# A change to a kernel

A Trainium2 kernel in raw Bass. Each change is traced through the code before it is run; then its result is given, and at the end why.

## The inputs

From the reference program:

~~~python
D_MODEL = 1024
BATCH = 1
SEQ = 512
DEPTH = 1
MIX_WIDTH = D_MODEL
ATT_WIDTH = MIX_WIDTH // 2
RWKV_WIDTH = MIX_WIDTH - ATT_WIDTH
HD_ATT = 64
H_ATT = ATT_WIDTH // HD_ATT
HD_RWKV = 64
H_RWKV = RWKV_WIDTH // HD_RWKV
Q_LORA = 256
KV_LATENT = 128
IDX_HEADS = 8
IDX_DIM = 64
TOPK_MAX = 256
Q_BLOCK = 128
NUM_BUCKETS = 32
MAX_DISTANCE = 128
DECAY_LORA = 64
AAA_LORA = 64
GATE_LORA = 160
GN_EPS = 64e-5
ATT_COLS = Q_LORA + KV_LATENT + IDX_DIM + IDX_HEADS
RWKV_COLS = 3 * RWKV_WIDTH + DECAY_LORA + AAA_LORA + GATE_LORA
IN_COLS = ATT_COLS + RWKV_COLS
D_FF = -(-8 * D_MODEL // 768) * 256
NORM_EPS = 1e-6
DEPTH_2 = 2
CHUNK = 64
RMS_EPS = 1e-6
D_FF_2 = 2816
POOL_WINDOWS = (2, 4, 8, 16)
POOL_GROUP = D_MODEL // 8
POOL_WIDTH = POOL_GROUP * len(POOL_WINDOWS)
FOX_HEADS = 8
FOX_HEAD_DIM = D_MODEL // (2 * FOX_HEADS)
FOX_WIDTH = FOX_HEADS * FOX_HEAD_DIM
AB_IN = POOL_WIDTH + 3 * FOX_WIDTH + FOX_HEADS
AB_MIX = POOL_WIDTH + FOX_WIDTH
MLA_HEADS = 16
MLA_V = 64
def setup_inputs(seed=0):
    out = dict(first_inputs(seed))
    for name, value in second_inputs(seed + 1).items():
        if name != "x":
            out[name + "_2"] = value
    return out
def setup_inputs(seed=0):
    import zlib
    import numpy as np
    out = dict(_drawn_inputs(seed))
    spreads = {}
    factors = {'mix_post_norm': 2.98,
     'ffn_post_norm': 3.696,
     'q_norm': 4.289,
     'kv_norm': 4.446,
     'idx_k_norm': 4.831,
     'w_decay_up': 8.0,
     'a0': 3.581,
     'k_k': 8.0,
     'k_a': 3.007,
     'ln_x_gain': 4.314,
     'ln_x_bias': 8.0,
     'mla_q_norm_2': 8.0,
     'mla_kv_norm_2': 8.0}
    for name, (base, spread) in spreads.items():
        noise = np.random.default_rng([zlib.crc32(name.encode()), seed]).standard_normal(out[name].shape)
        drawn = base * np.exp(spread * noise) if base else spread * noise
        out[name] = __import__('jax').numpy.asarray(drawn.astype(out[name].dtype))
    for name, factor in factors.items():
        out[name] = (out[name] * factor).astype(out[name].dtype)
    return out
~~~

## The kernel

This version passes the check below. Parts that the changes do not touch are left out, as marked.

~~~python
import math
from contextlib import ExitStack
import numpy as np
import concourse.bass as bass
from concourse import mybir
F32 = mybir.dt.float32
F32R = mybir.dt.float32r
I32 = mybir.dt.int32
ALU = mybir.AluOpType
ACT = mybir.ActivationFunctionType
AX = mybir.AxisListType
P = 128
T = 512
D = 1024
KD = D // P
F = 2816
KF = F // P
HD = 64
TB = T // P
# ... lines 20 to 46 left out
    at, out = base, {}
# ... lines 48 to 64 left out
    def add(self, name, count, src, marks=2, split=True):
# ... lines 66 to 83 left out
class Core:
    def __init__(self, nc, ctx, io, plan):
        self.nc, self.ctx, self.io, self.plan = nc, ctx, io, plan
        sb = lambda name, shape, dt=F32: ctx.enter_context(nc.sbuf_tensor(name, shape, dt))
# ... lines 88 to 96 left out
        self.bank = [ctx.enter_context(nc.psum_tensor(f"bank{i}", [P, 512], F32)) for i in range(8)]
# ... lines 98 to 102 left out
    def k(self, name):
        a, b = CONST[name]
        return self.const[:, a:b]
# ... lines 106 to 122 left out
class SumOfSquares:
    def __init__(self, K, st, tag, src, dst, bank):
        self.K, self.src, self.dst, self.bank = K, src, dst, bank
        self.s_sq, self.s_add, self.s_sum = st.sems(f"{tag}_squared", f"{tag}_added", f"{tag}_summed")
# ... lines 127 to 138 left out
        K, d = self.K, self.dst
# ... lines 140 to 147 left out
        K = self.K
        K.nc.scalar.activation(K.warm[:, :], K.k("eps")[:, 0:1], ACT.Sqrt)
class Rstd:
    def __init__(self, K, st, tag, bank, out, width, sums=None):
        self.K, self.bank, self.out, self.width, self.sums = K, bank, out, width, sums
        self.col = st.sb(f"{tag}_root", [P, TB])
        self.value = K.bank[out][:, :]
        self.s_root, self.s_inv, self.s_out = st.sems(f"{tag}_root", f"{tag}_inverse", f"{tag}_spread")
    def root(self, act):
        K = self.K
        if self.sums:
            act.wait_ge(self.sums.s_sum, 1)
        K.nc.scalar.activation(self.col[:, :], K.bank[self.bank][:, 0:TB], ACT.Sqrt, bias=K.k("eps")[:, 0:1],
                               scale=1.0 / self.width).then_inc(self.s_root, 1)
# ... lines 162 to 165 left out
        K = self.K
# ... lines 167 to 173 left out
class Split:
    PERIOD = 12
    def __init__(self, K, st, norm=None):
        self.K, self.nc, self.norm = K, K.nc, norm
        if norm:
            self.s_h, = st.sems("normed")
# ... lines 180 to 187 left out
        self.s_hh, self.s_hl, self.s_hl2 = st.sems("feat_high", "feat_low_even", "feat_low_odd")
    def high(self, act, name, r, t=0, words=SLOT):
        K, s = self.K, self.K.plan.segments[name]
# ... lines 191 to 196 left out
        self.nc.scalar.copy(self.wh[:, n % 2, 0:words], K.ring[:, n % RING, 0:words]).then_inc(K.high_done, 1)
    def low(self, dve, name, r, t=0, words=SLOT):
        K, s = self.K, self.K.plan.segments[name]
# ... lines 200 to 203 left out
    def chunk(self, pe, name, r, width, t=0):
        K, s = self.K, self.K.plan.segments[name]
# ... lines 206 to 225 left out
    def features_scalar(self, act):
        K = self.K
        if self.norm:
            for k in range(KD):
                act.wait_ge(self.s_h, k + 1)
                self.nc.scalar.copy(self.hh[:, k, :], K.h[:, k, :]).then_inc(self.s_hh, 1)
    def normed_vector(self, dve):
        K, v = self.K, self.nc.vector
        gain, shift = self.norm
        dve.wait_ge(self.rstd.s_out, 1)
        for k in range(KD):
            ins = v.scalar_tensor_tensor(K.h[:, k, :], K.x[:, k, :], gain(k), self.rstd.value, ALU.mult, ALU.mult)
            if shift:
                dve.drain()
                ins = v.tensor_scalar(K.h[:, k, :], K.h[:, k, :], shift(k), None, ALU.add)
            ins.then_inc(self.s_h, 1)
# ... lines 242 to 261 left out
    def feature(self, pe, k, wait, cols=slice(0, T)):
# ... lines 263 to 266 left out
    last, n = None, 0
# ... lines 268 to 275 left out
        last = pe.matmul(out, al, bh, start=False, stop=stop and cur is None)
# ... lines 277 to 279 left out
        last = pe.matmul(out, a, b, start=start and n == 0, stop=stop and n == len(pairs) - 1)
    return last
def stage(K, name):
    st = ExitStack()
# ... lines 284 to 293 left out
    st.sem = sem
    st.sb = lambda n, shape, dt=F32: st.enter_context(nc.sbuf_tensor(f"{name}_{n}", shape, dt))
    st.sems = lambda *ns: [sem(n) for n in ns]
    return st
def start_stage(K, xin_rows):
    nc, io = K.nc, K.io
    with stage(K, "start") as st:
        rows = st.sb("rows", [P, 2, P])
        xin = st.sb("xin", [P, TB, D])
        s_const, s_x, s_zero, s_turned, s_copied = st.sems("const", "x", "zero", "turned", "copied")
        s_rows, st.n_rows = st.sems("rows_a", "rows_b"), [0, 0]
# ... lines 305 to 313 left out
        with nc.Block() as block:
# ... lines 315 to 328 left out
            def _(dve):
                nc.vector.memset(rows[:, :, :], 0.0).then_inc(s_zero, 1)
# ... lines 331 to 337 left out
            def _(pe):
                pe.wait_ge(s_const, 16)
                pe.wait_ge(s_rows[0], 16 * st.n_rows[0])
                pe.transpose(K.bank[0][:, 0:N_A], rows[0:N_A, 0, :], K.k("ident")[0:N_A, 0:N_A]).then_inc(s_turned, 1)
                pe.wait_ge(s_rows[1], 16 * st.n_rows[1])
                pe.transpose(K.bank[1][:, 0:N_B], rows[0:N_B, 1, :], K.k("ident")[0:N_B, 0:N_B]).then_inc(s_turned, 1)
                pe.wait_ge(s_x, 16 * TB)
# ... lines 345 to 373 left out
class Modulation:
    def __init__(self, K, st, name, first):
        self.K, self.nc, self.name, self.first = K, K.nc, name, first
        self.seg = K.plan.segments[name]
        self.row = st.sb("row", [1, 2, WC])
        self.s_silu, self.s_row, self.s_turned = st.sems("silu_c", "row_out", "row_turned")
# ... lines 380 to 388 left out
        K = self.K
# ... lines 390 to 407 left out
        K = self.K
        self.nc.scalar.activation(K.coef[:, 0:8], K.par[:, COL["c"]:COL["c"] + 8], ACT.Silu).then_inc(self.s_silu, 1)
    def scalar(self, act):
        K = self.K
# ... lines 412 to 416 left out
        K, v, mod, coef = self.K, self.nc.vector, self.K.mod, self.K.coef
# ... lines 418 to 454 left out
        K.sum_bank = nxt.bank
def norm_stage(K, name, jobs, carry=False, loads=None):
    nc = K.nc
    with stage(K, name) as st:
        sq = st.sb("sq", [P, sum(len(job[0]) for job in jobs), T])
        s_w, = st.sems("written")
        sums, rstds, at = [], [], 0
        for j, (tiles, width, _) in enumerate(jobs):
# ... lines 463 to 466 left out
        with nc.Block() as block:
# ... lines 468 to 472 left out
            def _(act):
# ... lines 474 to 478 left out
                if carry:
                    for k in range(KD):
                        act.wait_ge(s_w, k + 1)
# ... lines 482 to 496 left out
            def _(dve):
# ... lines 498 to 501 left out
                for r, (tiles, _, write) in zip(rstds, jobs):
                    dve.wait_ge(r.s_out, 1)
                    for i in range(len(tiles)):
                        write(i, r.value, dve).then_inc(s_w, 1)
# ... lines 506 to 513 left out
    norm_stage(K, name, [(tiles_of(K.h), D, write)], carry=True)
# ... lines 515 to 526 left out
def ffn_stage(K, name, residual, norm):
# ... lines 528 to 530 left out
    with stage(K, name) as st:
        S = Split(K, st, norm)
        ah, al = st.sb("act_hi", [P, 8, T], F32R), st.sb("act_lo", [P, 8, T], F32R)
        g, a = st.sb("silu", [P, 2, T]), st.sb("act", [P, 2, T])
        s_silu, s_act, s_al, s_free = st.sems("silu", "act", "act_low", "out_read")
# ... lines 536 to 659 left out
def linear_stage(K, name, tiles, banks=8, scalar=lambda t: t % 2 == 1, extra=None, src=None, norm=None, carry=False):
# ... lines 661 to 663 left out
    with stage(K, name) as st:
        S = Split(K, st, norm)
        s_v, s_s = st.sems("vector_out", "scalar_out")
        nxt = SumOfSquares(K, st, "next", tiles_of(K.x), tiles_of(K.h), 7) if carry else None
        mine = [scalar(t) for t in range(len(tiles))]
        if "sems" in extra:
            extra["sems"](st)
# ... lines 671 to 677 left out
        with nc.Block() as block:
# ... lines 679 to 698 left out
            def evacuate(e, side, split):
                for n, (seg, j, words, members) in enumerate(chunks):
# ... lines 701 to 703 left out
                    for t in members:
                        if mine[t] == side:
                            e.wait_ge(K.tiles_done, plan.tile(seg, j, tiles[t][2]))
                            shape = tiles[t][5]
                            ins = tiles[t][6](K.bank[t % banks][0:shape[0], 0:shape[1]], "scalar" if side else "vector")
                            ins.then_inc(s_s if side else s_v, 1)
# ... lines 710 to 746 left out
def feature_pairs(c0, rows=P):
    return lambda S, pe, w, wait: (((w[0][:, k, c0:c0 + rows], w[1][:, k, c0:c0 + rows]), S.feature(pe, k, wait))
                                   for k in range(KD))
def token_pairs(b):
    return lambda S, pe, w, wait: ((S.feature(pe, k, wait, slice(b * P, (b + 1) * P)), (w[0][:, k, :], w[1][:, k, :]))
# ... lines 752 to 758 left out
    tiles = [(name, n // 2, n % 2, WC, feature_pairs((n % 2) * P), (P, T), evac(n), SLOT) for n in range(KD)]
    if residual:
        linear_stage(K, name, tiles, banks=7, scalar=lambda t: False, src=y, carry=True)
    else:
        linear_stage(K, name, tiles, src=y)
def finish_stage(K):
    nc = K.nc
    with stage(K, "finish") as st:
        out = st.sb("out", [P, TB, D])
        s_h, s_t, s_cv, s_ca, s_d = st.sems("normed", "turned", "copied_vector", "copied_scalar", "stored")
        R = Rstd(K, st, "norm", K.sum_bank, 7, D)
        with nc.Block() as block:
            @block.scalar
            def _(act):
                R.root(act)
                for half in range(2):
                    act.wait_ge(s_t, 4 * half + 4)
                    for t in (1, 3):
                        nc.scalar.copy(out[:, t, half * 512:half * 512 + 512], K.bank[2 * t + half][:, :]).then_inc(s_ca, 1)
# ... lines 778 to 798 left out
            def _(sp):
# ... lines 800 to 804 left out
                sp.wait_ge(s_d, 16 * 2 * TB)
def in_proj_stage(K, M, norm):
# ... lines 807 to 809 left out
    def shifted(t, rows, mu, dst):
        def go(bank, engine):
            nc.vector.wait_ge(box["part_done"], t - 2)
            return nc.vector.scalar_tensor_tensor(dst, bank, K.coef[0:rows, 40 + mu:41 + mu],
                                                  box["part"][0:rows, t % 2, 0:T], ALU.mult, ALU.add)
        return go
    tiles = [("in_q", 0, m, WC, feature_pairs(m * P), (P, T), copier(nc, M.cq[:, m, :]), SLOT) for m in range(2)]
# ... lines 817 to 821 left out
    for n, (seg, m, width, rows, dst) in enumerate((("in_lora", 0, WC, P, M.wa), ("in_lora", 1, WC, P, M.g), ("in_lora2", 0, 32, 32, M.g2))):
        tiles.append((seg, 0, m, width, feature_pairs(m * P, rows), (rows, T), shifted(15 + n, rows, 12 + n, dst[0:rows, :]), KD * width))
        mus.append(12 + n)
    def sems(st):
        box["wik"], box["wiw"] = st.sb("wik", [P, KD, 2 * IDX_D]), st.sb("wiw", [P, KD, 8])
        box["part"] = st.sb("part", [P, 2, T + 1])
        box["w"], box["side"], box["part_done"], box["zero"] = st.sems("side_in", "side", "part", "zero")
        box["evac"] = None
# ... lines 830 to 833 left out
    def tensor(pe):
        pe.wait_ge(box["w"], 48)
        product(pe, K.bank[6][:, :], [(box["wik"][:, k, :], K.h[:, k, :]) for k in range(KD)]).then_inc(box["side"], 1)
        for b in range(TB):
# ... lines 838 to 844 left out
    def helper(e, t, bank):
        seg, j, m, _, _, shape, _, _ = tiles[t]
        if mus[t] is None:
# ... lines 848 to 860 left out
    linear_stage(K, "inproj", tiles, banks=6, scalar=lambda t: False,
                 extra={"sems": sems, "box": box, "sync": sync, "tensor": tensor, "before": before, "helper": helper, "vector": vector}, norm=norm)
# ... lines 863 to 872 left out
def dsa_prep_stage(K, A, M):
    nc, io = K.nc, K.io
    with stage(K, "dsaprep") as st:
# ... lines 876 to 880 left out
        far = nc.dram_tensor("bias_by_distance", (8, 640), F32, kind="Internal").ap()
        s_rev, s_far, s_sh, s_pe, s_ev = st.sems("rev", "far", "sh", "pe", "ev")
# ... lines 883 to 885 left out
        idt = K.k("ident")
        put([(K.bank[0][0:8, :], rb[:, :], bucket[:, 0:512])], lambda: nc.scalar.copy(rev[:, 0:512], K.bank[0][0:8, :]))
        put([(K.bank[1][0:8, 0:128], rb[:, :], bucket[:, 512:640])],
            lambda: nc.scalar.activation(rev[:, 512:640], K.bank[1][0:8, 0:128], ACT.Copy, bias=-BIG, scale=0.0))
        n_rev = len(steps)
        put([(K.bank[2][:, n * P:(n + 1) * P], wuk[:, n * P:(n + 1) * P], None) for n in range(4)],
            lambda: nc.scalar.copy(wukt[:, :, :].rearrange("p a b -> p (a b)"), K.bank[2][:, :]))
        n_ukt = len(steps)
        put([(K.bank[3][:, b * P:(b + 1) * P], M.ckv[:, b * P:(b + 1) * P], None) for b in range(4)],
            lambda: nc.scalar.copy(A.ckvt[:, :, :].rearrange("p a b -> p (a b)"), K.bank[3][:, :]))
        for n in range(4):
            b = (4 + n) % 8
            put([(K.bank[b][:, :], wuq[:, k, n * P:(n + 1) * P], M.cq[:, k, :]) for k in range(2)],
                lambda n=n, b=b: nc.scalar.copy(q[:, n, :], K.bank[b][:, :]))
        n_q = len(steps)
        for n in range(4):
            put([(K.bank[n][:, :], wiq[:, k, n * P:(n + 1) * P], M.cq[:, k, :]) for k in range(2)],
                lambda n=n: nc.scalar.copy(A.iq[:, n, :], K.bank[n][:, :]))
        for h in range(8):
            r, b = slice((h % 2) * 64, (h % 2) * 64 + 64), (4 + h) % 8
            put([(K.bank[b][:, :], wukt[r, h // 2, :], q[r, h // 2, :])],
                lambda h=h, b=b: nc.scalar.mul(A.qa[:, h, :], K.bank[b][:, :], HD ** -0.5))
        n_flip = len(steps)
        for h in range(8):
            b = (4 + h) % 8
            put([(K.bank[b][:, :], K.k("flip"), shifted[:, h, :])],
                lambda h=h, b=b: nc.scalar.copy(A.bias[:, h, :], K.bank[b][:, :]))
        with nc.Block() as block:
            @block.sync
            def _(sp):
                sp.wait_ge(s_ev, n_rev)
# ... lines 917 to 920 left out
            def _(pe):
                pe.wait_ge(K.dsa_bias_in, 32)
                for n, (mms, _) in enumerate(steps):
# ... lines 924 to 928 left out
                    if need > 0:
                        pe.wait_ge(s_ev, need)
                    for m, (out, a, b) in enumerate(mms):
                        if b is None:
# ... lines 933 to 935 left out
                    last.then_inc(s_pe, 1)
            @block.scalar
            def _(act):
                for n, (_, evac) in enumerate(steps):
                    act.wait_ge(s_pe, n + 1)
                    evac().then_inc(s_ev, 1)
def topk_stage(K, A, M):
    nc = K.nc
    with stage(K, "topk") as st:
# ... lines 945 to 947 left out
        s_pe, s_relu, s_acc, s_done, s_mask = st.sems("dots", "relu", "acc", "scored", "masked")
        mod = Modulation(K, st, "mod3", 24)
        with nc.Block() as block:
# ... lines 951 to 954 left out
            def _(pe):
                for i in range(1, TB):
                    n = (i + 1) * P
                    for h in range(8):
                        m = (i - 1) * 8 + h
                        r = slice((h % 2) * 64, (h % 2) * 64 + 64)
                        if m >= 4:
                            pe.wait_ge(s_relu, m - 3)
                        pe.matmul(K.bank[m % 4][:, 0:n], A.iq[r, h // 2, i * P:(i + 1) * P], M.ik[r, 0:n],
                                  start=True, stop=True).then_inc(s_pe, 1)
                mod.tensor(pe)
            @block.scalar
            def _(act):
                for m in range(24):
                    n = (m // 8 + 2) * P
                    act.wait_ge(s_pe, m + 1)
# ... lines 971 to 975 left out
            def _(pool):
                for i in range(1, TB):
# ... lines 978 to 982 left out
            def _(dve):
                for m in range(24):
# ... lines 985 to 988 left out
                    if h == 0:
                        ins = nc.vector.tensor_scalar(acc, relu[:, m % 2, 0:n], w, None, ALU.mult)
                    else:
                        ins = nc.vector.scalar_tensor_tensor(acc, relu[:, m % 2, 0:n], w, acc, ALU.mult, ALU.add)
                    ins.then_inc(s_acc, 1)
                    if h == 7:
                        dve.drain()
                        dve.sem_inc(s_done, 1)
                    else:
                        dve.drain()
                for i in range(1, TB):
                    n = (i + 1) * P
                    buf = sc[:, i - 1, 0:n]
                    dve.wait_ge(s_mask, i)
                    for _ in range(TOPK // 8):
                        nc.vector.max(top[:, :], buf)
                        dve.drain()
                        nc.vector.match_replace(buf, top[:, :], buf, TAKEN)
# ... lines 1007 to 1013 stand in the diff
    shared = vw == 64
    with stage(K, name) as st:
        S = st.sb("S", [P, 6, T])
        pt = st.sb("pt", [P, 4, T])
        bm = st.sb("bm", [P, 4, T]) if prep else None
        stat = st.sb("stat", [P, 3, 4, 2])
        s_score, s_bm, s_biased, s_exp, s_norm, s_turned, s_pt, s_pv, s_out = st.sems(
            "scored", "bias_made", "biased", "exp", "normed", "turned", "probs_out", "pv", "out")
        lo = lambda h: (h % 2) * 64 if shared else 0
        width = lambda n: (items[n][1] + 1) * P
        with nc.Block() as block:
            @block.sync
            def _(sp):
                pass
            @block.tensor
            def _(pe):
                for j in range(NP + 3):
                    if j < NP:
                        if j >= 2:
# ... lines 1033 to 1039 stand in the diff
                            if m >= 2:
                                pe.wait_ge(s_pt, m - 1)
                            for s in range(items[m][1] + 1):
                                last = pe.transpose(K.bank[4 + m % 2][:, s * P:(s + 1) * P], S[:, m % 6, s * P:(s + 1) * P], K.k("ident"))
                            last.then_inc(s_turned, 1)
                    if j >= 3:
                        g = j - 3
                        pe.wait_ge(s_pt, 2 * g + 2)
                        if g >= 2 if shared else g >= 1:
                            pe.wait_ge(s_out, g - 1 if shared else 2 * g)
                        pair = (2 * g, 2 * g + 1)
                        blocks = items[2 * g][1] + 1
                        if shared:
                            for s in range(blocks):
                                for m in pair:
                                    h = items[m][0]
                                    last = pe.matmul(K.bank[6 + g % 2][lo(h):lo(h) + vw, 0:P], v(h, s), pt[:, m % 4, s * P:(s + 1) * P],
                                                     start=s == 0, stop=s == blocks - 1)
                            last.then_inc(s_pv, 1)
                        else:
                            for m in pair:
                                product(pe, K.bank[6 + m % 2][:, 0:P], [(v(items[m][0], s), pt[:, m % 4, s * P:(s + 1) * P])
                                                                        for s in range(blocks)]).then_inc(s_pv, 1)
            @block.gpsimd
            def _(pool):
                if prep:
                    for n, (h, i) in enumerate(items):
                        if n >= 4:
                            pool.wait_ge(s_biased, n // 2 - 1)
                        prep(pool, bm[:, n % 4, 0:width(n)], h, i).then_inc(s_bm, 1)
            @block.vector
            def _(dve):
                for j in range(NP + 1):
                    if j < NP:
                        at = stat[:, j % 3]
                        for n in (2 * j, 2 * j + 1):
                            h, i = items[n]
                            w = width(n)
                            dve.wait_ge(s_score, n + 1)
                            if prep:
# ... lines 1080 to 1082 left out
                            table = bm[:, n % 4, 0:w] if prep else bias(h, i)
# ... lines 1084 to 1087 left out
                    if j >= 1:
                        g = j - 1
                        at = stat[:, g % 3]
                        dve.wait_ge(s_exp, 2 * g + 2)
                        nc.vector.reciprocal(at[:, 3, :], at[:, 2, :])
                        dve.drain()
                        for m in (2 * g, 2 * g + 1):
                            w = width(m)
                            nc.vector.tensor_scalar(S[:, m % 6, 0:w], S[:, m % 6, 0:w], at[:, 3, m % 2:m % 2 + 1], None, ALU.mult).then_inc(s_norm, 1)
            @block.scalar
            def _(act):
                for j in range(NP + 3):
                    if j < NP:
                        act.wait_ge(s_biased, j + 1)
                        at = stat[:, j % 3]
                        for n in (2 * j, 2 * j + 1):
                            w = width(n)
                            nc.scalar.activation(S[:, n % 6, 0:w], S[:, n % 6, 0:w], ACT.Exp, bias=at[:, 1, n % 2:n % 2 + 1], scale=1.0,
                                                 accum_out=at[:, 2, n % 2:n % 2 + 1]).then_inc(s_exp, 1)
                    if 2 <= j <= NP + 1:
                        for m in (2 * j - 4, 2 * j - 3):
                            w = width(m)
# ... lines 1110 to 1112 left out
                            nc.scalar.copy(pt[:, m % 4, 0:w], K.bank[4 + m % 2][:, 0:w]).then_inc(s_pt, 1)
                    if j >= 3:
                        g = j - 3
                        h, i = items[2 * g]
                        if shared:
                            act.wait_ge(s_pv, g + 1)
                            nc.scalar.copy(dest(h, i), K.bank[6 + g % 2][:, 0:P]).then_inc(s_out, 1)
                        else:
                            for m in (2 * g, 2 * g + 1):
                                h, i = items[m]
                                act.wait_ge(s_pv, m + 1)
                                nc.scalar.copy(dest(h, i), K.bank[6 + m % 2][:, 0:P]).then_inc(s_out, 1)
def value_stage(K, A, y):
    nc = K.nc
    with stage(K, "value") as st:
        s_pe, = st.sems("pe")
        with nc.Block() as block:
            @block.tensor
            def _(pe):
                for h in range(8):
                    pe.matmul(K.bank[h // 2][(h % 2) * 64:(h % 2) * 64 + 64, :], A.wuv[:, h, :], A.o[:, h, :],
                              start=True, stop=True).then_inc(s_pe, 1)
            @block.vector
            def _(dve):
                for n in range(4):
                    dve.wait_ge(s_pe, 2 * n + 2)
# ... lines 1139 to 1141 left out
def mixer1(K, norm):
    nc = K.nc
    with ExitStack() as st:
        sb = lambda n, shape: st.enter_context(nc.sbuf_tensor(n, shape, F32))
# ... lines 1146 to 1153 left out
        with ExitStack() as as_:
# ... lines 1155 to 1157 left out
            A.iq, A.ckvt, A.bias = ab("iq", [P, 4, T]), ab("ckvt", [P, TB, P]), ab("bias", [P, 8, T])
# ... lines 1159 to 1166 left out
            def prep(pool, out, h, i):
                w = (i + 1) * P
                table = A.bias[:, h, 384 - i * P:384 - i * P + w]
                if i == 0:
                    return nc.gpsimd.tensor_copy(out, table)
                return nc.gpsimd.tensor_tensor(out, table, A.mask[:, i - 1, 0:w], ALU.add)
            attention_stage(K, "dsa", 8, P, lambda h, i: A.qa[:, h, i * P:(i + 1) * P], lambda h, w: M.ckv[:, 0:w],
                            lambda h, s: A.ckvt[:, s, :], P, lambda h, i: A.o[:, h, i * P:(i + 1) * P], prep=prep)
            value_stage(K, A, y)
        out_stage(K, "out1", lambda k: y[:, k, :], False)
def rwkv_prep_stage(K, M, R, p):
# ... lines 1178 to 1182 left out
    with stage(K, f"rprep{p}") as st:
        s_w, s_lora, s_dots, s_sig, s_kk, s_sq, s_norm, s_root, s_l, s_exp, s_bd, s_zero = st.sems(
            "w", "lora", "dots", "sigmoid", "kk", "square", "norm", "root", "logs", "exp", "scaled", "zero")
        mod = Modulation(K, st, f"mod2_{p}", 16 + 2 * p)
        with nc.Block() as block:
            @block.sync
            def _(sp):
                if p == 0:
                    sp.dma_start(R.wl[0:64, :], io["w_decay_up"][0]).then_inc(s_w, 16)
                    sp.dma_start(R.wl[64:128, :], io["w_aaa_up"][0]).then_inc(s_w, 16)
                K.stream(sp, K.plan.end(f"mod2_{p}") + RING)
            @block.tensor
            def _(pe):
                if p == 0:
                    pe.wait_ge(s_w, 32)
# ... lines 1198 to 1204 left out
            def _(act):
# ... lines 1206 to 1210 left out
                nc.scalar.activation(lw, K.bank[0][:, :], ACT.Sigmoid, bias=K.p("w0", p)).then_inc(s_sig, 1)
                act.wait_ge(s_dots, 2)
                nc.scalar.activation(a, K.bank[1][:, :], ACT.Sigmoid, bias=K.p("a0", p)).then_inc(s_sig, 1)
# ... lines 1214 to 1218 left out
                nc.scalar.activation(eA, eA, ACT.Exp).then_inc(s_exp, 1)
                nc.scalar.activation(eN, L, ACT.Exp, scale=-1.0).then_inc(s_exp, 1)
                nc.scalar.activation(eC, eC, ACT.Exp).then_inc(s_exp, 1)
                nc.scalar.activation(R.eP[:, :], L, ACT.Exp).then_inc(s_exp, 1)
                mod.scalar(act)
            @block.gpsimd
            def _(pool):
# ... lines 1226 to 1230 left out
                for hh in range(2):
                    q = slice(64 * hh, 64 * hh + 64)
                    nc.gpsimd.tensor_copy(R.bd[q, 5, :, q], chunks(v)[q])
                pool.wait_ge(s_bd, 1)
                pool.wait_ge(s_exp, 3)
                for hh in range(2):
                    q = slice(64 * hh, 64 * hh + 64)
# ... lines 1238 to 1240 left out
            def _(dve):
# ... lines 1242 to 1266 left out
                dve.wait_ge(s_exp, 1)
                for n, (x, e) in enumerate(((kk, eA), (a, eN), (k, eN))):
                    if n == 1:
                        dve.wait_ge(s_exp, 2)
# ... lines 1271 to 1273 left out
                dve.wait_ge(s_exp, 4)
                nc.vector.tensor_tensor(R.rt[:, :], r, R.eP[:, :], ALU.mult)
                mod.vector(dve)
def rwkv_chunk_stage(K, R, p, yout):
# ... lines 1278 to 1281 left out
    with stage(K, f"rchunk{p}") as st:
# ... lines 1283 to 1287 left out
                st.sb(f"{n}{g}", [P, 4, P]) for n in ("at", "akt", "nt", "t", "tt", "x", "rbk"))
            G.append(B)
        S = st.sb("state", [P, 2, P])
        s_pe, s_dve, s_act, s_sp, s_sv = st.sems("products", "vector_out", "scalar_out", "state_product", "state")
# ... lines 1292 to 1296 left out
        def group_steps(g):
# ... lines 1298 to 1329 left out
            for m, (n, dst) in enumerate(turns):
                extra.append((g, turn(n, b0 + 3), [("act", lambda dst=dst: a.copy(flat(dst), bank(3)))]))
            extra.append((g, full(lambda c: bd(BD_K, c), lambda c: bd(BD_A, c), b0 + 3),
                [("dve", lambda: v.tensor_tensor(B.akt[:, :, :], bank3(3), wide(K.k("strict")), ALU.mult))]))
            up = K.k("upto").unsqueeze(1).broadcast_to([P, 8, C])
# ... lines 1335 to 1337 left out
            extra.append((g, full(sl(B.akt), sl(B.vt), b0 + 3), [("act", lambda: a.copy(flat(B.akt), bank(3)))]))
            for s in LEVELS[1:]:
# ... lines 1340 to 1345 left out
                ev = [("dve", lambda: v.tensor_tensor(B.TT[:, :, :], bank3(2), B.TT[:, :, :], ALU.add))]
                if not last:
                    mms = full(sl(B.TT), sl(B.X), b0 + 1) + mms
                    ev = [("dve", lambda: v.tensor_tensor(B.T[:, :, :], bank3(1), B.T[:, :, :], ALU.add))] + ev
# ... lines 1350 to 1353 left out
            put(full(sl(B.TT), sl(B.at), b0), [("act", lambda: a.copy(flat(B.X), bank(0)))])
            put(full(sl(B.TT), sl(B.akt), b0 + 1), [("act", lambda: a.copy(flat(B.T), bank(1)))])
# ... lines 1356 to 1365 left out
            put(full(sl(B.bht), sl(takv), b0, P, 0, (sl(B.kht), sl(B.vt))),
                [("act", lambda: a.copy(R.Z[:, 4 * g:4 * g + 4, :].rearrange("p a b -> p (a b)"), bank(0)))])
            put(full(sl(takv), rb, b0 + 1, C, 0, (sl(B.vt), rk)),
                [("act", lambda: a.copy(sp4(R.Y), bank3(1)[:, :, 0:C]))])
            return out
        one, two = group_steps(0), group_steps(1)
        for x, z in zip(one, two):
# ... lines 1373 to 1376 left out
        with nc.Block() as block:
# ... lines 1378 to 1381 left out
            def _(pe):
                for n, (g, mms, _) in enumerate(steps):
# ... lines 1384 to 1389 left out
                    for out, l, r, start, stop in mms:
                        if r is None:
# ... lines 1392 to 1394 left out
                    last.then_inc(s_pe, 1)
# ... lines 1396 to 1404 left out
            def _(dve):
                for n, (g, _, evacs) in enumerate(steps):
                    if n_dve[n]:
                        dve.wait_ge(s_pe, n + 1)
# ... lines 1409 to 1423 left out
            def _(act):
                for n, (g, _, evacs) in enumerate(steps):
                    if n_act[n]:
                        act.wait_ge(s_pe, n + 1)
# ... lines 1428 to 1430 left out
def rwkv_finish_stage(K, M, y):
    nc, io = K.nc, K.io
    with stage(K, "rfin") as st:
# ... lines 1434 to 1437 left out
        s_w, s_mean, s_yc, s_sq, s_var, s_root, s_rk, s_bonus, s_done = st.sems(
            "w", "mean", "centred", "square", "var", "root", "rk", "bonus", "done")
        with nc.Block() as block:
            @block.sync
            def _(sp):
                sp.dma_start(wg[:, :], io["w_gate_up"][0, 0:P, :]).then_inc(s_w, 16)
                sp.dma_start(wg2[:, :], io["w_gate_up"][0, P:P + 32, :]).then_inc(s_w, 16)
            @block.tensor
            def _(pe):
                pe.wait_ge(s_w, 32)
# ... lines 1448 to 1459 left out
            def _(act):
                for p in range(4):
# ... lines 1462 to 1467 left out
                    nc.scalar.activation(rs[:, p % 2, :], K.bank[4 * (p % 2) + 3][:, :], ACT.Sqrt, bias=K.k("eps")[:, 1:2],
# ... lines 1469 to 1489 left out
def rwkv(K, M, y):
    nc = K.nc
    with ExitStack() as st:
        sb = lambda n, shape: st.enter_context(nc.sbuf_tensor(n, shape, F32))
        R = Bag()
# ... lines 1495 to 1506 left out
def ab_in_stage(K, B, norm):
    nc, io = K.nc, K.io
    tiles = []
# ... lines 1510 to 1513 left out
    for j in range(2):
        for b in range(TB):
# ... lines 1516 to 1518 left out
    def sems(st):
        box["w"], box["pe"] = st.sems("wf", "f")
    def sync(sp):
        sp.dma_start(wf[:, :, :], io["ab_w_in_2"][0].rearrange("(k p) n -> p k n", p=P)[:, :, AB_F:AB_F + 8]).then_inc(box["w"], 16)
    def tensor(pe):
        pe.wait_ge(box["w"], 16)
        product(pe, K.bank[7][0:8, :], [(wf[:, k, :], K.h[:, k, :]) for k in range(KD)]).then_inc(box["pe"], 1)
    def vector(dve):
        dve.wait_ge(box["pe"], 1)
        nc.vector.tensor_scalar(B.z[:, :], K.bank[7][0:8, :], K.p("ab_b_forget_2")[0:8, :], None, ALU.add)
    linear_stage(K, "abin", tiles, banks=7, extra={"sems": sems, "sync": sync, "tensor": tensor, "vector": vector}, norm=norm)
def fox_prep_stage(K, B, y):
    nc, io = K.nc, K.io
    with stage(K, "foxprep") as st:
        e, l, one = st.sb("e", [8, T]), st.sb("l", [8, T]), st.sb("one", [8, T])
        inv = st.sb("inv", [P, 4, T])
# ... lines 1535 to 1542 stand in the diff
                for g in range(4):
                    sp.dma_start(inv[:, g, :], io["window"][g].partition_broadcast(P)).then_inc(s_w, 16)
                sp.dma_start(wp[:, :, :], io["pool_w_2"][0].rearrange("g k n -> k g n")).then_inc(s_w, 16)
            @block.gpsimd
            def _(pool):
                nc.gpsimd.memset(B.u[:, :, 0:PAD], 0.0)
                nc.gpsimd.memset(acc[:, :, 0:PAD], 0.0)
                pool.drain()
                pool.wait_ge(s_w, 80)
                for g in range(4):
                    cur = B.u[:, g, :]
                    for n in range(g + 1):
                        d = 1 << n
                        nc.gpsimd.tensor_tensor(acc[:, n % 2, PAD:], cur[:, PAD:], cur[:, PAD - d:T + PAD - d], ALU.add)
                        pool.drain()
                        cur = acc[:, n % 2, :]
                    nc.gpsimd.tensor_tensor(dif[:, g, :], cur[:, PAD:], inv[:, g, :], ALU.mult)
                    pool.drain()
                    nc.gpsimd.tensor_tensor(dif[:, g, :], dif[:, g, :], B.u[:, g, PAD:], ALU.subtract).then_inc(s_pool, 1)
            @block.scalar
            def _(act):
                act.wait_ge(s_z, 1)
# ... lines 1565 to 1579 stand in the diff
                nc.vector.tensor_scalar(e[:, :], e[:, :], 1.0, None, ALU.add).then_inc(s_e1, 1)
# ... lines 1581 to 1603 stand in the diff
def mixer2(K, norm):
    nc = K.nc
# ... lines 1606 to 1627 stand in the diff
MH = 16
TWO_PI_HI = 6.28125
TWO_PI_MID = float(np.float32(int((2 * math.pi - 6.28125) * 2 ** 20) / 2 ** 20))
TWO_PI_LO = 2 * math.pi - TWO_PI_HI - TWO_PI_MID
ROUND = 12582912.0
def mla_in_stage(K, B, norm):
    nc, io = K.nc, K.io
    w_in = io["mla_w_in_2"][0].rearrange("(k p) n -> p k n", p=P)
    tiles = [("mla_q", 0, m, WC, feature_pairs(m * P), (P, T), copier(nc, B.cq[:, m, :]), SLOT) for m in range(2)]
    tiles.append(("mla_kv", 0, 0, P, feature_pairs(0), (P, T), copier(nc, B.ckv[:, :]), KD * P))
    box = {}
    R = slice(64, 96)
    def sems(st):
        box["w"], box["pe"], box["pos"], box["ang"], box["sin"], box["rope"] = st.sems("wr", "rope", "pos", "angle", "sin", "rotated")
        box["wr"] = st.sb("wr", [P, KD, 2 * ROPE])
        box["pos_i"] = st.sb("pos_i", [P, T], I32)
        box["ang_t"], box["turn"] = st.sb("ang", [P, T]), st.sb("turn", [P, T])
# ... lines 1645 to 1684 left out
    linear_stage(K, "mlain", tiles, banks=4, scalar=lambda t: True,
                 extra={"sems": sems, "sync": sync, "tensor": tensor, "scalar": scalar, "before": before, "vector": vector}, norm=norm)
# ... lines 1687 to 1692 left out
def mla_prep_stage(K, B):
    nc, io = K.nc, K.io
    R = slice(64, 96)
    swap = K.h
    with stage(K, "mlaprep") as st:
        wq, wkv = B.wq, B.wkv
        s_pe, s_v, s_s, s_swap, s_q, s_rot, s_cos = st.sems("pe", "vector_out", "scalar_out", "swapped", "q", "rotated", "cos_part")
# ... lines 1700 to 1704 left out
        for b in range(TB):
# ... lines 1706 to 1708 left out
        with nc.Block() as block:
# ... lines 1710 to 1722 left out
            def _(pe):
                pe.wait_ge(K.mla_weights_in, 48)
                for t, (rows, _, pairs, _, _) in enumerate(steps):
                    if t >= 8:
                        pe.wait_ge(s_s if t % 2 else s_v, (t - 8) // 2 + 1)
                    product(pe, K.bank[t % 8][0:rows, :], pairs).then_inc(s_pe, 1)
            wide = lambda ap: ap[R, :].unsqueeze(1).broadcast_to([ROPE, 4, T])
            turned = lambda g: (B.Q[R, 4 * g:4 * g + 4, :], swap[R, 4 * (g % 2):4 * (g % 2) + 4, :])
            def rotate(g):
                q, w = turned(g)
# ... lines 1733 to 1737 left out
            def evacuate(e, side):
                for t, (rows, _, _, dst, scale) in enumerate(steps):
                    if side == 0 and t >= 12 and t % 4 == 0 and t // 4 - 3 < 4:
                        rotate(t // 4 - 3)
                    if t % 2 == side:
                        e.wait_ge(s_pe, t + 1)
                        if isinstance(dst, tuple):
                            copier(nc, dst[0])(K.bank[t % 8][0:64, :], "scalar" if side else "vector")
                            dst, rows = dst[1], slice(64, P)
                        else:
                            rows = slice(0, rows)
                        copier(nc, dst, scale)(K.bank[t % 8][rows, :], "scalar" if side else "vector").then_inc(s_s if side else s_v, 1)
            @block.scalar
            def _(act):
                nc.scalar.copy(B.K[R, :, :], B.kr[R, :].unsqueeze(1).broadcast_to([ROPE, MH, T]))
# ... lines 1753 to 1757 left out
            def _(pool):
                for g in range(4):
                    pool.wait_ge(s_q, g + 1)
                    q, _ = turned(g)
                    nc.gpsimd.tensor_tensor(q, q, wide(B.cos), ALU.mult).then_inc(s_cos, 1)
def mixer3(K, norm):
    nc = K.nc
    with ExitStack() as st:
        sb = lambda n, shape: st.enter_context(nc.sbuf_tensor(n, shape, F32))
        B = Bag()
        B.cq, B.ckv, B.sin, B.cos, B.kr = sb("mcq", [P, 2, T]), sb("mckv", [P, T]), sb("msin", [P, T]), sb("mcos", [P, T]), sb("mkr", [P, T])
        mla_in_stage(K, B, norm)
        with ExitStack() as inner:
            isb = lambda n, shape: inner.enter_context(nc.sbuf_tensor(n, shape, F32))
            B.V = isb("mV", [P, TB, 1024])
# ... lines 1773 to 1775 left out
def mla_body(K, B):
    nc = K.nc
    with ExitStack() as st:
# ... lines 1779 to 1785 left out
        r = lambda h: slice((h % 2) * 64, (h % 2) * 64 + 64)
        attention_stage(K, "mla", MH, QK, lambda h, i: B.Q[:, h, i * P:(i + 1) * P], lambda h, w: B.K[:, h, 0:w],
                        lambda h, s: B.V[:, s, h * 64:(h + 1) * 64], 64, lambda h, i: y[:, h // 2, i * P:(i + 1) * P],
                        bias=lambda h, i: K.k("chunked")[:, 384 - i * P:384 - i * P + (i + 1) * P])
def build(nc, io):
    plan = Plan()
    def cols(w, a, width):
        v = w.rearrange("(k p) n -> p k n", p=P)
        return lambda c: v[:, :, a + width * c:a + width * (c + 1)]
# ... lines 1795 to 1824 left out
        K = Core(nc, ctx, io, plan)
# ... lines 1826 to 1850 left out
    same = (i // C) == (j // C)
# ... lines 1852 to 1901 left out
~~~

## The check

Each version is built for the chip and then run in the instruction-level simulator with its race detector on. The run must end, and the outputs must be finite and agree with the reference within bounds. A version can fail by a data race, a semaphore race, a deadlock, NaN or inf, wrong values, a read of memory that it has not written, or a refusal by the build. The simulator fills memory that was never written with NaN and refuses most reads of bytes that still belong to an earlier tile.

## Change 1, to the kernel above

~~~diff
--- before.py
+++ after.py
@@ -1007,7 +1007,7 @@
                         dve.drain()
                     nc.vector.tensor_scalar(A.mask[:, i - 1, 0:n], buf, TAKEN, -BIG, ALU.not_equal, ALU.mult)
                 mod.vector(dve)
-def attention_stage(K, name, H, rows, q, k, v, vw, dest, bias=None, prep=None):
+def attention_stage(K, name, H, rows, q, k, v, vw, dest, bias=None, prep=None, decay=None):
     nc = K.nc
     items = [(h + e, i) for h in range(0, H, 2) for i in range(TB) for e in range(2)]
     N, NP = len(items), len(items) // 2
@@ -1033,7 +1033,13 @@
                             pe.wait_ge(s_biased, j - 1)
                         for n in (2 * j, 2 * j + 1):
                             h, i = items[n]
-                            pe.matmul(K.bank[n % 4][:, 0:width(n)], q(h, i), k(h, width(n)), start=True, stop=True).then_inc(s_score, 1)
+                            ins = pe.matmul(K.bank[n % 4][:, 0:width(n)], q(h, i), k(h, width(n)), start=True, stop=decay is None)
+                            if decay is None:
+                                ins.then_inc(s_score, 1)
+                        for n in (2 * j, 2 * j + 1) if decay else ():
+                            h, i = items[n]
+                            a, b = decay(h, i, width(n))
+                            pe.matmul(K.bank[n % 4][:, 0:width(n)], a, b, start=False, stop=True).then_inc(s_score, 1)
                     if 2 <= j <= NP + 1:
                         for m in (2 * j - 4, 2 * j - 3):
                             pe.wait_ge(s_norm, m + 1)
@@ -1535,8 +1541,8 @@
         wp = st.sb("wp", [P, 4, P])
         acc = st.sb("acc", [P, 2, T + PAD])
         dif = st.sb("dif", [P, 4, T])
-        s_w, s_z, s_exp, s_e1, s_ln, s_F, s_pe, s_ev, s_dif, s_pool, s_pp = st.sems(
-            "w", "z", "exp", "e1", "ln", "F", "turned", "out", "dif", "pool", "pooled")
+        ff, pick = st.sb("ff", [40, T]), st.sb("pick", [40, 8])
+        s_w, s_z, s_exp, s_e1, s_ln, s_F, s_pool, s_pp = st.sems("w", "z", "exp", "e1", "ln", "F", "pool", "pooled")
         with nc.Block() as block:
             @block.sync
             def _(sp):
@@ -1565,15 +1571,16 @@
                 nc.scalar.activation(e[:, :], e[:, :], ACT.Exp).then_inc(s_exp, 1)
                 act.wait_ge(s_e1, 1)
                 nc.scalar.activation(l[:, :], e[:, :], ACT.Ln).then_inc(s_ln, 1)
-                act.wait_ge(s_pe, 1)
-                nc.scalar.copy(B.F[:, :], K.bank[0][:, 0:32])
-                for h in range(8):
-                    act.wait_ge(s_pe, 2 + h)
-                    nc.scalar.copy(B.nF[:, h, :], K.bank[1 + h % 2][:, :]).then_inc(s_ev, 1)
+                act.wait_ge(s_F, 1)
+                for h in range(0, 8, 2):
+                    nc.scalar.mul(B.fq[:, h, :], ff[:, :], pick[:, h:h + 1])
             @block.vector
             def _(dve):
                 nc.vector.tensor_scalar(e[:, :], B.z[:, :], -1.0, None, ALU.mult)
                 nc.vector.memset(one[:, :], 1.0)
+                nc.vector.memset(ff[:, :], 1.0)
+                nc.vector.memset(B.fk[:, :], 1.0)
+                nc.vector.tensor_tensor(pick[:, :], K.k("ident")[0:40, 0:8], K.k("ident")[0:40, 32:40], ALU.add)
                 dve.drain()
                 nc.vector.tensor_tensor(e[:, :], e[:, :], B.z[:, :], ALU.min).then_inc(s_z, 1)
                 dve.wait_ge(s_exp, 1)
@@ -1581,23 +1588,16 @@
                 dve.wait_ge(s_ln, 1)
                 nc.vector.scalar_tensor_tensor(l[:, :], B.z[:, :], 0.0, l[:, :], ALU.min, ALU.subtract)
                 dve.drain()
-                nc.vector.tensor_tensor_scan(B.z[:, :], one[:, :], l[:, :], 0.0, ALU.mult, ALU.add)
+                nc.vector.tensor_tensor_scan(ff[0:8, :], one[:, :], l[:, :], 0.0, ALU.mult, ALU.add).then_inc(s_F, 1)
                 dve.drain()
-                nc.vector.tensor_scalar(e[:, :], B.z[:, :], -1.0, None, ALU.mult).then_inc(s_F, 1)
+                nc.vector.tensor_scalar(B.fk[32:40, :], ff[0:8, :], -1.0, None, ALU.mult)
+                for h in range(1, 8, 2):
+                    nc.vector.tensor_scalar(B.fq[:, h, :], ff[:, :], pick[:, h:h + 1], None, ALU.mult)
                 for g in range(4):
                     dve.wait_ge(s_pp, g + 1)
                     nc.vector.tensor_scalar(y[:, g, :], K.bank[4 + g][:, :], K.p("pool_scale_2", g), None, ALU.mult)
             @block.tensor
             def _(pe):
-                pe.wait_ge(s_F, 1)
-                for b in range(TB):
-                    last = pe.transpose(K.bank[0][:, 8 * b:8 * b + 8], B.z[:, b * P:(b + 1) * P], K.k("ident")[0:8, 0:8])
-                last.then_inc(s_pe, 1)
-                for h in range(8):
-                    if h >= 2:
-                        pe.wait_ge(s_ev, h - 1)
-                    pe.matmul(K.bank[1 + h % 2][:, :], K.k("ident")[0:8, h:h + 1].broadcast_to([8, P]), e[:, :],
-                              start=True, stop=True).then_inc(s_pe, 1)
                 for g in range(4):
                     pe.wait_ge(s_pool, g + 1)
                     pe.matmul(K.bank[4 + g][:, :], wp[:, g, :], dif[:, g, :], start=True, stop=True).then_inc(s_pp, 1)
@@ -1606,22 +1606,20 @@
     with ExitStack() as st:
         sb = lambda n, shape: st.enter_context(nc.sbuf_tensor(n, shape, F32))
         B = Bag()
-        B.q, B.k, B.v, B.F = sb("fq", [P, 4, T]), sb("fk", [P, 4, T]), sb("fv", [P, TB, 512]), sb("fF", [P, 32])
-        B.nF = sb("fnF", [P, 8, T])
+        B.q, B.k, B.v = sb("fq", [P, 4, T]), sb("fk", [P, 4, T]), sb("fv", [P, TB, 512])
+        B.fq, B.fk = sb("fdecay_q", [40, 8, T]), sb("fdecay_k", [40, T])
         y = K.h
         with ExitStack() as inner:
             isb = lambda n, shape: inner.enter_context(nc.sbuf_tensor(n, shape, F32))
             B.u, B.wf, B.z = isb("fu", [P, 4, T + PAD]), isb("fwf", [P, KD, 8]), isb("fz", [8, T])
             ab_in_stage(K, B, norm)
             fox_prep_stage(K, B, y)
-        def prep(pool, out, h, i):
-            w = (i + 1) * P
-            nc.gpsimd.tensor_scalar(out, B.nF[:, h, 0:w], B.F[:, 8 * i + h:8 * i + h + 1], None, ALU.add)
-            pool.drain()
-            return nc.gpsimd.tensor_tensor(out[:, w - P:w], out[:, w - P:w], K.k("causal")[:, T - P:T], ALU.add)
         r = lambda h: slice((h % 2) * 64, (h % 2) * 64 + 64)
+        d = lambda h: slice((h % 2) * 64, (h % 2) * 64 + 40)
         attention_stage(K, "fox", 8, HD, lambda h, i: B.q[r(h), h // 2, i * P:(i + 1) * P], lambda h, w: B.k[r(h), h // 2, 0:w],
-                        lambda h, s: B.v[:, s, h * 64:(h + 1) * 64], 64, lambda h, i: y[:, 4 + h // 2, i * P:(i + 1) * P], prep=prep)
+                        lambda h, s: B.v[:, s, h * 64:(h + 1) * 64], 64, lambda h, i: y[:, 4 + h // 2, i * P:(i + 1) * P],
+                        bias=lambda h, i: K.k("causal")[:, 384 - i * P:384 - i * P + (i + 1) * P],
+                        decay=lambda h, i, w: (B.fq[:, h, i * P:(i + 1) * P], B.fk[:, 0:w]))
         out_stage(K, "ab_out", lambda k: y[:, k, :], True)
 ROPE = 32
 QK = 96
~~~

### Trace

1. The hunks, in order.
- `attention_stage` gains `decay=None`.
- The score loop sets `stop=decay is None` and moves the `s_score` increment. It adds a second matmul per item into `K.bank[n % 4]`.
- `fox_prep_stage` adds `ff` [40, T] and `pick` [40, 8], and drops `s_pe`, `s_ev` and `s_dif`.
- ScalarE waits on `s_F` and writes the even heads of `B.fq`.
- VectorE adds two memsets and `pick`. Its scan now goes into `ff[0:8]`, then it writes `B.fk[32:40]` and the odd heads of `B.fq`.
- TensorE loses the transposes and broadcasts into banks 0 to 2.
- `mixer2` replaces `B.F` and `B.nF` by `B.fq` [40, 8, T] and `B.fk` [40, T]. It replaces `prep` by `bias` plus `decay`, and defines `d` without using it.

2. Algebra of the decay. `pick` is `ident[0:40, 0:8]` plus `ident[0:40, 32:40]`, so column h holds 1 at rows h and 32+h. `ff` holds F in rows 0 to 7 and 1 in rows 8 to 39. Hence `fq[:, h, t]` is F_h(t) at row h, 1 at row 32+h, and 0 elsewhere. `fk` is 1 in rows 0 to 31 and -F in rows 32 to 39. The dot product is F_h(t)·1 + 1·(-F_h(s)). For h = 0 the rows are 0 and 32; for h = 7 they are 7 and 39. The old `prep` added `B.F` (F at the query) to `B.nF` (-F at the key), so the term is unchanged. The operands stay F32, as in the removed broadcast.

3. Is any byte of `ff`, `fk`, `pick` or `fq` read unwritten? The memsets cover all 40 rows of `ff` and `fk`, and `pick` is written whole. All three precede the first `dve.drain()`. The scan overwrites `ff[0:8]` after that drain and carries `.then_inc(s_F, 1)`. ScalarE does `act.wait_ge(s_F, 1)` before its `mul`, so it sees the drained memsets, `pick` and the scan. VectorE drains after the scan before reading `ff[0:8]`. Even h by ScalarE (0, 2, 4, 6) and odd h by VectorE (1, 3, 5, 7) cover eight heads, in disjoint columns. Both engines only read `ff` and `pick` then. Every byte has a writer.

4. Operand legality. `ff[0:8]` to `fk[32:40]` starts at partitions 0 and 32; the Vector page treats input and output start quadrants separately and only holds the instruction. `pick`'s two `ident` inputs both start at partition 0, so the quadrant hang clause is not met. `nc.scalar.mul` takes `pick[:, h:h + 1]`, a [40, 1] operand; the Trainium skill says ScalarE's scale may be a per-partition pointer. GpSimd gets no new operand, since its `prep` is gone.

5. Removed waits in foxprep. ScalarE no longer waits on `s_pe`, and TensorE no longer waits on `s_F` or `s_ev`. TensorE's first act is now `pe.wait_ge(s_pool, g + 1)`, and its output goes to banks 4 to 7. VectorE's readers wait on `s_pp`. Bank 7 was last read in the earlier `abin` stage's `vector`, which belongs to another block. Nothing increments or waits on a dropped semaphore: `s_z`, `s_exp`, `s_e1`, `s_ln` each keep one increment and one wait. No cycle appears: z, exp, e1, ln, F run forward.

6. Who holds `fq` until attention? The last writes carry no semaphore and the readers are TensorE instructions in the next stage. The block's end lies between; the old `nc.scalar.copy(B.F...)` and the `y` writes relied on the same boundary. The exit code of the block and stage is left out, and no printed line contradicts that ordering.

7. Score counts. For j = 0 the order is main 0, main 1, decay 0 with `s_score` = 1, decay 1 with `s_score` = 2. VectorE waits `n + 1`, so 1 and 2. For j = 5, items 10 and 11 use banks 2 and 3, last held by items 6 and 7 of j = 3; `pe.wait_ge(s_biased, j - 1)` is 4, meaning j = 0 to 3 are biased. For the last, j = 15, items 30 and 31 take banks 2 and 3 after `s_biased` 14, covering j = 13. The increment sits on the finishing matmul, so no partial score is released.

8. Does the accumulation hold? Main starts with `start=True` in bank n % 4, and the decay uses `start=False` over the same 128 partitions and the same `width(n)` columns. The other main goes to another bank, so its clear does not reach the first group. For i = 3, width 512, each fills one 2 KiB bank.

9. Can the two matmuls of an odd head collide? For item 1, head 1, main reads q rows 64 to 127, while `decay` returns `B.fq[:, ...]` at partitions 0 to 39. The unused `d` would have picked 64 to 103. So bank 1 is written from two row tiles, which the Trainium skill's PSUM page says must not access one bank at the same time. Main 0 and main 1 can run side by side, then decay 0 needs row tile 0 after main 0, and decay 1 follows decay 0 on row tile 0. Both items of a pair have equal width (same i), so main 1 is about one matmul ahead of decay 1. The same page says matmuls start and complete in program order. This separation comes from the split loops, but no semaphore enforces it. The even head stays on row tile 0 throughout. Overlap is thus unlikely but not formally excluded.

10. Bias without `prep`. `bm` is None and `table` is `bias(h, i)`. For i = 0 the slice is 384:512; for i = 3 it is 0:512. Old code read `K.k("causal")[:, T - P:T]`, so 512 columns exist. The values of the first 384 columns are built in left-out lines; a causal table of that width has them open for past keys, and `chunked` is indexed alike. The lines applying the table are left out, but they served callers with `prep` and with `bias` before.

11. Space. `fq` is 16 KiB per partition, as `nF` was; `fk` adds 2 KiB against 128 bytes for `F`; `ff` adds 2 KiB in foxprep; attention loses the 8 KiB `bm`. The total cannot be formed, and the growth is about 4 KiB in foxprep.

12. Weighing. Semaphores, initial values and algebra close. The one live risk is bank n % 4 taking odd-head writes from row tiles 64 and 0, possible rather than certain. The line that holds it is the second loop `for n in (2 * j, 2 * j + 1) if decay else ()`, which places decay 0 between main 1 and decay 1 on an in-order engine. The forecast leans to a pass, with a bank conflict as the likeliest failure.

Verdict before the run: it passes the check (chance of passing: 62 in 100).

### Result

The version failed with a data race.

~~~text
PsumBankConflict: PSUM bank conflict (core 0): PE WRITE(bank1) and the earlier PE WRITE(bank1) both use PSUM bank 1, partitions 0-31, and nothing orders them: the earlier instruction is PE instruction #6074 and engine PE is only synchronized with PE instructions through #6072. PSUM collision: two Tensor Engine matmuls from different row tiles (stationary operands at SBUF partitions 64 and 0, tiling mode 64x128) write the same PSUM bank quadrant (partitions 0-127 and 0-127) without ordering. The PE array runs different row tiles of one tiling mode concurrently; on trn2 this is NRT error 1004 (PSUM_COLLISION) at 4 or more fp32 columns per matmul and silently wrong sums at 1-2 columns.
Prior Instruction I-11089 :  PE Matmult out=[dt.float32@bank1_set:[[512, 128], [1, 128]]] in=[dt.float32@fk_set+131072:[[2048, 64], [1, 128]], dt.float32@fq_set+131072:[[2048, 64], [1, 128]]] start_tensor_calc=True stop_tensor_calc=False tile_size=(64, 128) tile_position=(64, 0) 
Current Instruction I-11091 :  PE Matmult out=[dt.float32@bank1_set:[[512, 128], [1, 128]]] in=[dt.float32@fdecay_k_set:[[512, 40], [1, 128]], dt.float32@fdecay_q_set+512:[[4096, 40], [1, 128]]] start_tensor_calc=False stop_tensor_calc=True tile_size=(64, 128) tile_position=(0, 0)  update:S[fox_scored]++1
~~~

## Trying a fix

Step 9 found it: prior #6074 is head 1's main on row tile (64, 0), current the decay from `fdecay_q` at (0, 0), both in bank1. PE is synchronized only through #6072, so loop order did not order them. Odd heads need decay rows at partition 64.

~~~diff
--- before.py
+++ after.py
@@ -1542,5 +1542,5 @@
         acc = st.sb("acc", [P, 2, T + PAD])
         dif = st.sb("dif", [P, 4, T])
-        ff, pick = st.sb("ff", [40, T]), st.sb("pick", [40, 8])
+        ff, pick = st.sb("ff", [104, T]), st.sb("pick", [104, 8])
         s_w, s_z, s_exp, s_e1, s_ln, s_F, s_pool, s_pp = st.sems("w", "z", "exp", "e1", "ln", "F", "pool", "pooled")
         with nc.Block() as block:
@@ -1574,5 +1574,5 @@
                 act.wait_ge(s_F, 1)
                 for h in range(0, 8, 2):
-                    nc.scalar.mul(B.fq[:, h, :], ff[:, :], pick[:, h:h + 1])
+                    nc.scalar.mul(B.fq[0:40, h, :], ff[0:40, :], pick[0:40, h:h + 1])
             @block.vector
             def _(dve):
@@ -1581,5 +1581,6 @@
                 nc.vector.memset(ff[:, :], 1.0)
                 nc.vector.memset(B.fk[:, :], 1.0)
-                nc.vector.tensor_tensor(pick[:, :], K.k("ident")[0:40, 0:8], K.k("ident")[0:40, 32:40], ALU.add)
+                nc.vector.tensor_tensor(pick[0:40, :], K.k("ident")[0:40, 0:8], K.k("ident")[0:40, 32:40], ALU.add)
+                nc.vector.tensor_tensor(pick[64:104, :], K.k("ident")[64:104, 64:72], K.k("ident")[64:104, 96:104], ALU.add)
                 dve.drain()
                 nc.vector.tensor_tensor(e[:, :], e[:, :], B.z[:, :], ALU.min).then_inc(s_z, 1)
@@ -1589,9 +1590,12 @@
                 nc.vector.scalar_tensor_tensor(l[:, :], B.z[:, :], 0.0, l[:, :], ALU.min, ALU.subtract)
                 dve.drain()
-                nc.vector.tensor_tensor_scan(ff[0:8, :], one[:, :], l[:, :], 0.0, ALU.mult, ALU.add).then_inc(s_F, 1)
+                nc.vector.tensor_tensor_scan(ff[0:8, :], one[:, :], l[:, :], 0.0, ALU.mult, ALU.add)
+                dve.drain()
+                nc.vector.tensor_copy(ff[64:72, :], ff[0:8, :]).then_inc(s_F, 1)
                 dve.drain()
                 nc.vector.tensor_scalar(B.fk[32:40, :], ff[0:8, :], -1.0, None, ALU.mult)
+                nc.vector.tensor_scalar(B.fk[96:104, :], ff[0:8, :], -1.0, None, ALU.mult)
                 for h in range(1, 8, 2):
-                    nc.vector.tensor_scalar(B.fq[:, h, :], ff[:, :], pick[:, h:h + 1], None, ALU.mult)
+                    nc.vector.tensor_scalar(B.fq[64:104, h, :], ff[64:104, :], pick[64:104, h:h + 1], None, ALU.mult)
                 for g in range(4):
                     dve.wait_ge(s_pp, g + 1)
@@ -1608,5 +1612,5 @@
         B = Bag()
         B.q, B.k, B.v = sb("fq", [P, 4, T]), sb("fk", [P, 4, T]), sb("fv", [P, TB, 512])
-        B.fq, B.fk = sb("fdecay_q", [40, 8, T]), sb("fdecay_k", [40, T])
+        B.fq, B.fk = sb("fdecay_q", [104, 8, T]), sb("fdecay_k", [104, T])
         y = K.h
         with ExitStack() as inner:
@@ -1620,5 +1624,5 @@
                         lambda h, s: B.v[:, s, h * 64:(h + 1) * 64], 64, lambda h, i: y[:, 4 + h // 2, i * P:(i + 1) * P],
                         bias=lambda h, i: K.k("causal")[:, 384 - i * P:384 - i * P + (i + 1) * P],
-                        decay=lambda h, i, w: (B.fq[:, h, i * P:(i + 1) * P], B.fk[:, 0:w]))
+                        decay=lambda h, i, w: (B.fq[d(h), h, i * P:(i + 1) * P], B.fk[d(h), 0:w]))
         out_stage(K, "ab_out", lambda k: y[:, k, :], True)
 ROPE = 32
~~~

Banks 1 and 3 now take both odd-head writes from row tile 64, banks 0 and 2 both even-head writes from row tile 0, so queue order suffices. Rows 64 to 103 repeat the same algebra, and bytes per partition do not grow. `s_F` moves to the copy, after the drained scan. What remains is a later fault the race hid: the first 384 columns of `causal` and the left-out lines applying the table. A pass is likely. Chance of passing: 86 in 100.

The patched version passed the check.

The run confirms that odd-head score pairs sharing a row tile satisfy the check, and that the values stay within bounds; the patched version was not run on a chip. The patch cures the fault and keeps the decay in the matmul. ScalarE's even heads now also wait for the copy into `ff[64:72, :]`, which they do not read. No other printed caller passes `decay`.

## Why change 1 failed

The PSUM page leaves it to software to keep different row tiles from writing one bank at the same time; on the TensorE, in-order issue is not that ordering. Before the change each score group was a single matmul, and `s_biased` stood between two uses of its bank.

A run on the chip can fail too: the PSUM page measured error 1004 for such writes. This pair's overlap on a chip is not run.

The trace in hindsight. Step 9 found the exact pair, "bank 1 is written from two row tiles", then set it aside because "matmuls start and complete in program order" and decay 0 lies between. The TensorE page, in the same part that states in-order completion, has tiles of different row groups start about 4 ns apart and run together. Step 9 itself noted that "no semaphore enforces it", which decides the case under a checker that demands ordering. Decay 0 shares row tile 0 with decay 1 and orders nothing between main 1 and decay 1.

Step 12 then called the risk "possible rather than certain", though the pair recurs for every item of an odd head. It also named the second loop as "the line that holds it"; that loop only places decay 0 between the two writes.

Step 8 asked about start flags and bank contents, which hold. The doubt that step 10 left about the mask is answered by the patched version, which keeps that `bias` and passes. The slice `d`, which step 1 noted as unused, is what the patch puts to use.

To carry over. When two matmuls write the same quadrant of one PSUM bank, in one accumulation group or not, compare the start partitions of their operands. If they sit on different row tiles of one tiling mode, put a wait between them, move them to one row tile, or give them separate banks; program order on TensorE is not enough.
